# A change to a kernel

A Trainium2 kernel in raw Bass. Each change is traced through the code before it is run; then its result is given, and at the end why.

## The inputs

From the reference program:

~~~python
D_MODEL = 1024
BATCH = 1
SEQ = 256
DEPTH = 2
DEC_BATCH = 8
DEC_SEQ = 16
PAST_LEN = 256
CHUNK = 64
N_A = DEPTH // 2
N_B = DEPTH - N_A
GMLP_BLOCK = 128
D_GATE = 2 * D_MODEL
N_SG = 8
SG_W = D_GATE // N_SG
N_HEADS = 8
NOPE_DIM = 64
ROPE_DIM = 32
V_DIM = 64
Q_RANK = 384
KV_RANK = 256
ROPE_THETA = 10000.0
Q_BLOCK = 128
SCALE = (NOPE_DIM + ROPE_DIM) ** -0.5
N_EGROUPS = 4
EXPERTS_PER_GROUP = 4
N_EXPERTS = N_EGROUPS * EXPERTS_PER_GROUP
TOP_K = 2
D_EXPERT = 512
EPS = 1e-6
NEG = -1e30
kernel_name = 'yoco_gmlp_mla_hmoe_stream_step'
~~~

The reference program's inputs, by name, type and shape:

~~~text
x_prompt: float32 [1, 256, 1024]
x_sample: float32 [8, 16, 1024]
cache_ckv: float32 [8, 256, 256]
cache_krope: float32 [8, 256, 32]
norm_mix: float32 [2, 1024]
norm_ffn: float32 [2, 1024]
gm_w_in: float32 [1, 1024, 4096]
gm_b_in: float32 [1, 4096]
gm_ln_g: float32 [1, 2048]
gm_ln_b: float32 [1, 2048]
gm_w_s: float32 [1, 8, 128, 128]
gm_b_s: float32 [1, 8, 128]
gm_w_out: float32 [1, 2048, 1024]
gm_b_out: float32 [1, 1024]
kv_norm: float32 [1024]
w_dkv: float32 [1024, 288]
kv_a_norm: float32 [256]
k_rope_norm: float32 [32]
w_uk: float32 [256, 8, 64]
w_uv: float32 [256, 8, 64]
k_nope_norm: float32 [64]
w_dq: float32 [1, 1024, 384]
q_a_norm: float32 [1, 384]
w_uq: float32 [1, 384, 8, 96]
q_nope_norm: float32 [1, 64]
q_rope_norm: float32 [1, 32]
w_o: float32 [1, 512, 1024]
moe_w_group: float32 [2, 1024, 4]
moe_b_group: float32 [2, 4]
moe_w_expert: float32 [2, 1024, 16]
moe_b_expert: float32 [2, 16]
moe_w1: float32 [2, 16, 1024, 512]
moe_w3: float32 [2, 16, 1024, 512]
moe_w2: float32 [2, 16, 512, 1024]
~~~

## The kernel

This version passes the check below. Parts that the changes do not touch are left out, as marked.

~~~python
from contextlib import ExitStack
import numpy as np
import concourse.bass as bass
from concourse import mybir
ALU = mybir.AluOpType
ACT = mybir.ActivationFunctionType
AX = mybir.AxisListType
F32 = mybir.dt.float32
F32R = mybir.dt.float32r
I32 = mybir.dt.int32
U32 = mybir.dt.uint32
P = 128
TILES = 3
SAMPLE = 2
TOK = TILES * P
D = 1024
KD = D // P
# ... lines 18 to 21 left out
SEQ, DECB, DECS, PAST = 256, 8, 16, 256
CHUNK = 64
HEADS, NOPE, ROPE, VD = 8, 64, 32, 64
QK = NOPE + ROPE
QR, KVR = 384, 256
SCALE = QK ** -0.5
NG, EPG = 4, 4
NE = NG * EPG
DE = 512
KE = DE // P
EPS = 1e-6
BIG = 1e30
NEG = -1e30
SLOTS = 2 * TOK
CAP = 72
EXTRA = SLOTS // (CAP + 1)
ROWS = SLOTS + CAP
WCOL = 4096
N_IN, N_OUT = 8, 4
V_STORED, LAT_STORED = 16, 16 + 96
M_MOE = [N_IN + N_OUT, N_IN + N_OUT + 3 * NE]
C_ID, C_UP, C_ONE = 0, 128, 256
# ... lines 44 to 46 left out
C_IOTA = C_RANKW + 16
# ... lines 48 to 54 stand in the diff
    c[:, C_UP:C_UP + P] = np.triu(np.ones((P, P)), 1)
# ... lines 56 to 64 left out
    c[:, C_RANKW:C_RANKW + 16] = 32 - np.arange(16)
    c[:, C_IOTA:C_IOTA + 16] = np.arange(16)
    for x in range(2):
# ... lines 68 to 73 stand in the diff
    top = ExitStack()
    with top:
        def sem(name):
            return top.enter_context(nc.semaphore(name))
        def sb(name, shape, dt=F32, scope=top):
            return scope.enter_context(nc.sbuf_tensor(name, shape, dt))
        xrows = nc.dram_tensor("moe_xrows", (ROWS, D), F32, kind="Internal").ap()
        yrows = nc.dram_tensor("moe_yrows", (ROWS, D), F32, kind="Internal").ap()
        h = sb("h", [P, TILES, D])
        const = sb("const", [P, CONST_W])
        ident, upper, ones = const[:, C_ID:C_ID + P], const[:, C_UP:C_UP + P], const[:, C_ONE:C_ONE + P]
        with ExitStack() as before:
            raw = sb("raw", [P, 3, WCOL], F32, before)
        raw_lo = sb("raw_lo", [P, 3, WCOL], F32R)
        gain = sb("gain", [P, D])
# ... lines 89 to 94 stand in the diff
        dve_step, act_step = sem("dve_step"), sem("act_step")
        steps = {"dve": 0, "act": 0}
        def dve_link(v, ins):
            steps["dve"] += 1
            ins.then_inc(dve_step, 1)
            v.wait_ge(dve_step, steps["dve"])
        def act_link(a, ins):
            steps["act"] += 1
            ins.then_inc(act_step, 1)
            a.wait_ge(act_step, steps["act"])
# ... lines 105 to 128 left out
        def split_product(pe, m, outs, xh, xl, wh, wl, nk, halves, start=True, stop=True):
# ... lines 130 to 169 left out
        ld_const, ld_gain, ld_ws, ld_route = map(sem, ["ld_const", "ld_gain", "ld_ws", "ld_route"])
# ... lines 171 to 173 left out
        gm_xn, gm_xT, gm_xh, gm_xl = map(sem, ["gm_xn", "gm_xT", "gm_xh", "gm_xl"])
# ... lines 175 to 194 left out
        def gm_sync(sp):
# ... lines 196 to 203 left out
            for m in range(1, N_IN + N_OUT):
# ... lines 205 to 207 left out
                dst = raw_in(m % 2) if m < N_IN else raw_out(m % 2)
# ... lines 209 to 254 left out
        def gm_vector(v):
# ... lines 256 to 300 left out
            gate_pairs(v, 6)
# ... lines 302 to 307 stand in the diff
                else:
                    v.wait_ge(w_used, N_IN + N_OUT)
                nc.vector.tensor_tensor(h[:, t].rearrange("p (c n) -> p c n", c=2), h[:, t].rearrange("p (c n) -> p c n", c=2),
# ... lines 311 to 317 stand in the diff
            for p in (p0, p0 + 1):
# ... lines 319 to 350 left out
        def gm_scalar(a):
            a.wait_ge(ws_zeroed, 1)
            for t in range(TILES):
                a.wait_ge(ld_h[t], 16)
# ... lines 355 to 360 stand in the diff
            gm_split_h(a, 1)
# ... lines 362 to 410 left out
        def gm_tensor(pe):
# ... lines 412 to 423 left out
            def v_high(m, ks):
                wh, wl = views(m)
# ... lines 426 to 432 left out
            def v_low(m):
                wh, wl = views(m)
# ... lines 435 to 512 left out
            def out_high(m, j, t):
                wh, wl = views(m)
# ... lines 515 to 521 left out
            def out_low(m, j, t):
                wh, wl = views(m)
# ... lines 524 to 545 left out
        moe = ExitStack()
        w_hi = [sb(f"moe_wh{i}", [P, WCOL], F32R, moe) for i in range(2)]
# ... lines 548 to 556 left out
        w_lo = [raw_lo[:, 0, :], raw_lo[:, 1, :], raw_lo[:, 2, :], low3[:], low4[:], low5[:]]
# ... lines 558 to 563 left out
        rows = sb("moe_rows", [P, 4, D], F32, moe)
        NT = NG + NE
        logit = sb("rt_logit", [P, TILES, NT], F32, moe)
# ... lines 567 to 585 stand in the diff
        ovt = sb("rt_over_table", [P, 2 * EXTRA + 1], F32, moe)
        ovt_i = sb("rt_over_table_i", [P, 2 * EXTRA + 1], I32, moe)
        moe.close()
        xT_rows = [rows[:, 3], spare[:, 0], rows[:, 3]]
        y_rows = [rows[:, i] for i in range(4)] + [spare[:, i] for i in range(2)]
        BX, BA, BB, BH, BY, BR = 0, 2, 3, 4, 5, 7
# ... lines 592 to 597 stand in the diff
        silu_done, hid_done = sem("silu_done"), sem("hid_done")
        hT_done, hh_ready, hl_ready = sem("hT_done"), sem("hh_ready"), sem("hl_ready")
        y_out, y_stored, y_final = sem("y_out"), sem("y_stored"), sem("y_final")
        y_back, combined = [sem(f"y_back{t}") for t in range(TILES)], sem("combined")
        over = [{k: sem(f"over{l}_{k}") for k in ("w", "x", "pe", "act", "hid", "st")} for l in range(2)]
# ... lines 603 to 608 stand in the diff
        def w_in_expert(l, name, e):
            w = A[name][l, bass.ds(e, 1)]
            return w.rearrange("o (p k) n -> p (o k) n", p=P)
# ... lines 612 to 681 stand in the diff
            with sp.Fori(0, EXTRA) as i:
# ... lines 683 to 688 stand in the diff
                        sp.dma_start(moe_w_view(raw[:, slot, :], KE if slot == 2 else KD),
# ... lines 690 to 696 stand in the diff
                step(e, e % 2, e // 2)
            with eng.Fori(0, (NE - 4) // 2) as i:
# ... lines 699 to 701 left out
        def is_first(e):
            return isinstance(e, int) and e == 0
        def is_last(e):
            return isinstance(e, int) and e == NE - 1
        def moe_pool(g, l):
            if l == 0:
                g.dma_start(xrows[SLOTS:ROWS], A["x_prompt"][0, 0:CAP, :]).then_inc(pad_written, 16)
                g.wait_ge(gm_xn, 2 * TILES)
# ... lines 710 to 712 left out
                g.dma_start(gain[:], A["kv_norm"].rearrange("(a n) -> a n", a=1).partition_broadcast(P)).then_inc(ld_kvg, 16)
# ... lines 714 to 726 stand in the diff
            t_ = tmp[:, :, 0:n]
            w = const[:, C_RANKW:C_RANKW + n].unsqueeze(1).to_broadcast(shape)
            dve_link(v, nc.vector.tensor_reduce(value, x, AX.X, ALU.max))
            dve_link(v, nc.vector.tensor_tensor(t_, x, value.unsqueeze(2).to_broadcast(shape), ALU.is_equal))
            dve_link(v, nc.vector.tensor_tensor(t_, t_, w, ALU.mult))
            dve_link(v, nc.vector.tensor_reduce(key, t_, AX.X, ALU.max))
            dve_link(v, nc.vector.tensor_tensor(out, t_, key.unsqueeze(2).to_broadcast(shape), ALU.is_equal))
# ... lines 734 to 741 left out
        def route_vector(v, l):
            inverse_of_roots(v)
            for t in range(TILES):
# ... lines 745 to 796 stand in the diff
            dve_link(v, nc.vector.tensor_scalar(o[:, 1], c0, 0.0, None, ALU.is_gt))
            for n in range(1, (TOK - 1) // CAP):
# ... lines 799 to 804 left out
            nc.vector.tensor_copy(ovt[0:1, 2 * EXTRA:2 * EXTRA + 1], o[:, 2, NE - 1:NE]).then_inc(dve_step, 1)
# ... lines 806 to 817 left out
        def route_scalar(a, l):
            def square(t):
                a.wait_ge(h_mixed, TILES * l + t + 1)
                act_link(a, nc.scalar.activation(squares_junk[:], h[:, t], ACT.Square, accum_out=stat[:, 0, t:t + 1]))
            def xT_copy(t):
                n = TILES * l + t
                a.wait_ge(rt_xT, n + 1)
                if t == 2:
                    a.wait_ge(rt_logits, n - 1)
# ... lines 827 to 835 stand in the diff
                                 scale=1.0 / D).then_inc(rms_ready, 1)
# ... lines 837 to 839 left out
            a.wait_ge(rt_picked, 2 * l + 2)
            nc.scalar.activation(ex[:], ex[:], ACT.Exp).then_inc(rt_exp, 1)
        def route_tensor(pe, l):
# ... lines 843 to 850 left out
            def logits(t):
# ... lines 852 to 855 left out
                last.then_inc(rt_logits, 1)
# ... lines 857 to 859 left out
            transpose_rows(2)
# ... lines 861 to 879 stand in the diff
            return ps[:, BX:BX + 2, 0:4 * CAP].rearrange("p b (k t) -> p b k t", t=CAP)
        def x_part(x):
            return x[:].rearrange("p (b k) t -> p b k t", b=2)
        def moe_scalar(a, l):
            E0 = NE * l
            def x_high(e, par):
                a.wait_ge(xT_done, E0 + e + 1)
                nc.scalar.activation(x_part(xsplit[par][0]), x_banks(), ACT.Copy).then_inc(xh_ready, 1)
            def hidden_high(e):
                a.wait_ge(hT_done, E0 + e + 1)
                nc.scalar.activation(hth[:], ps[:, BH, 0:KE * CAP].rearrange("p (k t) -> p k t", t=CAP), ACT.Copy
# ... lines 891 to 899 stand in the diff
                at_least(a, hid_done, E0 + e)
                nc.scalar.activation(sil[:], ps[0:CAP, BA], ACT.Silu).then_inc(silu_done, 1)
                if not is_first(e):
                    hidden_high(e - 1)
# ... lines 904 to 909 stand in the diff
                    moe_split_h(a, l, 4, 1, 4, 0)
                else:
# ... lines 912 to 920 stand in the diff
            with a.Fori(0, EXTRA) as i:
                with a.If(n_over > i):
                    a.wait_ge(s["pe"], 4 * i + 1)
                    nc.scalar.activation(rows[:, 1, 0:KD * CAP].rearrange("p (b k t) -> p b k t", b=2, t=CAP), x_banks(),
                                         ACT.Copy).then_inc(s["act"], 1)
# ... lines 926 to 928 left out
                    nc.scalar.activation(rows[:, 3, 0:KE * CAP], ps[:, BH, 0:KE * CAP], ACT.Copy).then_inc(s["act"], 1)
                    a.wait_ge(s["pe"], 4 * i + 4)
                    nc.scalar.activation(rows[0:CAP, 2].rearrange("p (b n) -> p b n", b=2), ps[0:CAP, BY:BY + 2],
                                         ACT.Copy).then_inc(s["act"], 1)
        def moe_vector(v, l):
            E0 = NE * l
            def x_low(e, par):
                v.wait_ge(xh_ready, E0 + e + 1)
                nc.vector.tensor_tensor(x_part(xsplit[par][1]), x_banks(), x_part(xsplit[par][0]).bitcast(F32),
                                        ALU.subtract).then_inc(xl_ready, 1)
            def hidden_low(e):
                v.wait_ge(hh_ready, E0 + e + 1)
# ... lines 941 to 946 stand in the diff
                    hidden_low(e - 1)
                moe_split_l(v, l, *([3, 0, 3] if is_first(e) else [3 * e + 2, 2, 5 if par else 2]))
                v.wait_ge(w_used, M_MOE[l] + (2 if is_first(e) else 3 * e + 1))
                v.wait_ge(silu_done, E0 + e + 1)
# ... lines 951 to 976 left out
# ... lines 977 to 990 stand in the diff
            def transpose_hidden(e):
                pe.wait_ge(hid_done, E0 + e + 1)
                at_least(pe, hl_ready, E0 + e)
                for k in range(KE):
# ... lines 995 to 1007 stand in the diff
                at_least(pe, silu_done, E0 + e)
                product_x(e, par, *([0, 0, 0] if f else [3 * e - 1, 2, 2 if par else 5]), BA).then_inc(w_used, 1)
                if not f:
# ... lines 1011 to 1017 stand in the diff
# ... lines 1018 to 1050 left out
        at = ExitStack()
        KC = 2 * P
# ... lines 1053 to 1056 left out
        krT = sb("at_krT", [QK, DECB + 1, KC], F32, at)
        rinv = sb("at_rinv", [P, DECB, KALL], F32, at)
        qa = sb("at_qa", [P, 2, DECB, HEADS * DECS], F32, at)
        sqT = qa[:].rearrange("p s b n -> p s (b n)")
        pcT = sb("at_pcT", [P, 2, HEADS, DECB, DECS], F32, at)
        wukT = pcT[0:QK].rearrange("p s h b q -> p (s h b q)").rearrange("p (h n) -> p h n", h=HEADS)
        gain2 = sb("at_gain", [P, D], F32, at)
        work = sb("at_work", [P, 4, D], F32, at)
        c_sb = sb("at_c", [P, TILES, KVR + ROPE], F32, at)
        q_sb = sb("at_q", [P, TILES, HEADS, QK], F32, at)
        kr = sb("at_krope", [P, TILES, ROPE], F32, at)
        rot = raw[:, 2, WCOL - 2 * 24 * 16:].rearrange("p (i n c) -> p i n c", i=2, c=ROPE // 2)
        g_kva, g_kr = sb("at_g_kva", [P, KVR], F32, at), sb("at_g_kr", [P, ROPE], F32, at)
# ... lines 1070 to 1081 left out
        cTn = sb("at_cTn", [P, 2, P], F32, at)
        q_words = q_sb[:].rearrange("p t h n -> p (t h n)")
        s_sb = q_words[:, 0:2 * KALL].rearrange("p (a k) -> p a k", a=2)
        psT = q_words[:, 2 * KALL:4 * KALL].rearrange("p (a k) -> p a k", a=2)
        sst = sb("at_sample_stat", [P, 2, 3], F32, at)
        oT = sb("at_oT", [P, 4, TOK], F32, at)
        rmax = sb("at_rmax", [P, HEADS], F32, at)
        rsum = sb("at_rsum", [P, HEADS], F32, at)
        at.close()
        p_sb = work[:, 0:2].rearrange("p a n -> p (a n)")
# ... lines 1092 to 1101 left out
        ld_at2 = sem("ld_at2")
# ... lines 1103 to 1110 stand in the diff
        sm_o, pads_zeroed = sem("sm_o"), sem("pads_zeroed")
        at_xn, at_xT, at_xc, at_proj, at_projc = map(sem, ["at_xn", "at_xTd", "at_xc", "at_proj", "at_projc"])
# ... lines 1113 to 1120 left out
        at_y = sem("at_y")
# ... lines 1122 to 1128 left out
        def load_cached(sp, half):
            n = slice(8 * half, 8 * half + 8)
            sp.dma_start(cst[:, n, 0:KVR], A["cache_ckv"].rearrange("b (t p) r -> p (b t) r", p=P)[:, n]
                         ).then_inc(ld_cache[half], 16)
# ... lines 1133 to 1140 stand in the diff
            sp.dma_start(w_dkv, A["w_dkv"].rearrange("(k p) n -> p k n", p=P)).then_inc(ld_at, 16)
# ... lines 1142 to 1170 left out
        def scale_rows(v, x, a, b, st, gain_row=None):
            y = x[:, :, a:b]
            shape = [P, x.shape[1], b - a]
# ... lines 1174 to 1192 left out
        def at_vector(v):
# ... lines 1194 to 1238 left out
            shape = [P, TILES, HEADS, 16]
# ... lines 1240 to 1244 left out
            nc.vector.tensor_scalar(new_rinv[:], ps[:, 7, 0:P], 1.0 / NOPE, EPS, ALU.mult, ALU.add).then_inc(nw_rinv, 1)
# ... lines 1246 to 1257 left out
            nc.vector.tensor_copy(oT[0:VD, :, SEQ:], o3[0:VD, :, 0]).then_inc(at_o, 1)
# ... lines 1259 to 1267 stand in the diff
        def mean_squares(v, half):
            v.wait_ge(ch_ssq, 4 * half + 4)
            nc.vector.tensor_scalar(rinv[:, 4 * half:4 * half + 4, 0:KC], ps[:, 6:8].rearrange("p b (x k) -> p (b x) k", x=2),
                                    1.0 / NOPE, EPS, ALU.mult, ALU.add).then_inc(ch_rms, 1)
# ... lines 1272 to 1340 left out
        def at_scalar(a):
# ... lines 1342 to 1363 left out
            for t in range(TILES):
# ... lines 1365 to 1373 left out
                nc.scalar.activation(c_sb[:, t], ps[:, 4, 0:KVR + ROPE], ACT.Copy).then_inc(at_projc, 1)
                nc.scalar.activation(cq_sb[:, t], ps[:, 5, 0:QR], ACT.Copy).then_inc(at_projc, 1)
# ... lines 1376 to 1380 left out
            for t in range(TILES):
# ... lines 1382 to 1384 left out
                nc.scalar.activation(cqT[:], ps[:, 6, 0:QR].rearrange("p (k t) -> p k t", k=3), ACT.Copy).then_inc(at_cqTc, 1)
                a.wait_ge(at_qd, t + 1)
                nc.scalar.activation(q_sb[:, t].rearrange("p (b h) n -> p b (h n)", b=2), ps[:, 4:6, 0:QR], ACT.Copy
# ... lines 1388 to 1398 stand in the diff
                if t < SAMPLE:
                    nc.scalar.activation(qT[:, t].rearrange("p h n -> p (h n)"), src, ACT.Copy,
# ... lines 1401 to 1405 left out
            a.wait_ge(nw_rinv, 1)
            nc.scalar.activation(new_rinv[:], new_rinv[:], ACT.Sqrt).then_inc(sq_ready, 1)
# ... lines 1408 to 1465 left out
        def at_tensor(pe):
# ... lines 1467 to 1473 left out
            def turn_cache(b):
                if b:
                    pe.wait_ge(ch_c, 2 * b)
                for i in range(2):
                    row = cst[:, 2 * b + i]
# ... lines 1479 to 1552 left out
            pe.wait_ge(at_qc, TILES)
# ... lines 1554 to 1568 stand in the diff
            pe.wait_ge(at_qn, 1)
# ... lines 1570 to 1642 left out
            pe.wait_ge(sm_pcc, DECB)
# ... lines 1644 to 1651 left out
            for t in range(TILES):
                for c in range(2):
# ... lines 1654 to 1660 stand in the diff
                for k in range(2):
                    last = nc.tensor.transpose(ps[:, 0, k * P:(k + 1) * P], c_sb[:, n, k * P:(k + 1) * P], ident)
# ... lines 1663 to 1734 left out
def kernel(**inputs):
# ... lines 1736 to 1741 left out
    for name in _INS:
        a = _np.ascontiguousarray(inputs[name])
        arrays[f"in_{name}_dram"] = a
        ins[name] = nc.dram_tensor(f"in_{name}_dram", a.shape, _mybir.dt.from_np(a.dtype), kind="ExternalInput").ap()
    arrays["in_const_dram"] = constants()
    ins["const"] = nc.dram_tensor("in_const_dram", (P, CONST_W), _mybir.dt.float32, kind="ExternalInput").ap()
    for i, (shape, dtype) in enumerate(_OUTS):
# ... lines 1749 to 1753 left out
~~~

## The check

Each version is built for the chip and then run in the instruction-level simulator with its race detector on. The run must end, and the outputs must be finite and agree with the reference within bounds. A version can fail by a data race, a semaphore race, a deadlock, NaN or inf, wrong values, a read of memory that it has not written, or a refusal by the build. The simulator fills memory that was never written with NaN and refuses most reads of bytes that still belong to an earlier tile.

## Change 1, to the kernel above

~~~diff
--- before.py
+++ after.py
@@ -48,7 +48,8 @@
 C_HEADS = C_IOTA + 16
 C_OWN = C_HEADS + 224
 C_EPS = C_OWN + 240
-CONST_W = C_EPS + 1
+C_SLOT = C_EPS + 1
+CONST_W = C_SLOT + CAP
 def constants():
     c = np.zeros((P, CONST_W), np.float32)
     c[:, C_ID:C_ID + P] = np.eye(P)
@@ -68,6 +69,7 @@
         c[NOPE * x:NOPE * (x + 1), C_HEADS + 96 + DECS * x:C_HEADS + 96 + DECS * (x + 1)] = 1.0
     c[:, C_OWN:C_EPS] = NEG
     c[:, C_EPS] = EPS
+    c[:, C_SLOT:C_SLOT + CAP] = np.arange(1, CAP + 1)
     c[:, C_OWN + P - DECS:C_OWN + P] = 0.0
     return c
 def build(nc, A, O):
@@ -89,6 +91,7 @@
         stat = sb("stat", [P, 2, 4])
         wroute = sb("wroute", [P, 2, KD, NG + NE])
         broute = sb("broute", [P, 2, NG + NE])
+        sums = sb("rt_sums", [P, 2 * P], F32R)
         ps = top.enter_context(nc.psum_tensor("ps", [P, 8, 512], F32))
         raw_loaded = [sem(f"raw_loaded{i}") for i in range(6)]
         wh_ready, wl_ready, w_used = sem("wh_ready"), sem("wl_ready"), sem("w_used")
@@ -302,6 +305,7 @@
             for m in range(N_IN + 1, N_IN + N_OUT):
                 gm_split_l(v, m)
             moe_split_l(v, 0, 0, 0, 0)
+            nc.vector.memset(picked[:, TILES].bitcast(F32), 0.0).then_inc(gm_xn, 1)
             for t in range(TILES):
                 if t < TILES - 1:
                     v.wait_ge(part_done, 12 + t + 1)
@@ -311,7 +315,7 @@
                                         ps[:, 2 * t:2 * t + 2], ALU.add).then_inc(h_mixed, 1)
                 weigh_rows(v, 0, t)
         def gm_xl_part(v, t):
-            v.wait_ge(gm_xh, t + 1)
+            v.wait_ge(gm_xh, t + 2)
             nc.vector.tensor_tensor(xtl[:, :, t * P:(t + 1) * P], ps[:, 2 * t:2 * t + 2].rearrange("p b (k t) -> p (b k) t", t=P),
                                     xth[:, :, t * P:(t + 1) * P].bitcast(F32), ALU.subtract).then_inc(gm_xl, 1)
         def gate_pairs(v, p0):
@@ -355,6 +359,8 @@
                 act_link(a, nc.scalar.activation(squares[:, 0:D], h[:, t], ACT.Square, accum_out=stat[:, 0, t:t + 1]))
                 nc.scalar.activation(stat[:, 1, t:t + 1], stat[:, 0, t:t + 1], ACT.Sqrt, bias=gmst[:, 19:20],
                                      scale=1.0 / D).then_inc(rms_ready, 1)
+            a.wait_ge(ld_const, 32)
+            nc.scalar.activation(sums[:], const[:, C_UP:C_UP + 2 * P], ACT.Copy).then_inc(gm_xh, 1)
             for t in range(TILES):
                 gm_xh_part(a, t)
             gm_split_h(a, 0)
@@ -567,19 +573,23 @@
         gsel = sb("rt_group", [P, TILES, NG], F32, moe)
         pen = sb("rt_penalty", [P, TILES, NG], F32, moe)
         lem = sb("rt_in_group", [P, TILES, NE], F32, moe)
-        pick = [sb(f"rt_pick{i}", [P, TILES, NE], F32, moe) for i in range(2)]
+        pick = sb("rt_pick", [P, 2, TILES, NE], F32, moe)
         tmp = sb("rt_tmp", [P, TILES, NE], F32, moe)
         best = sb("rt_best", [P, 6, TILES], F32, moe)
         ex = sb("rt_exp", [P, TILES, NG + 1], F32, moe)
         wts = sb("rt_weight", [P, 2, TILES], F32, moe)
-        picked = sb("rt_picked", [P, TILES, NE], F32, moe)
+        picked = sb("rt_picked", [P, TILES + 1, NE], F32R, moe)
+        spot = sb("rt_spot", [P, TILES, NE], F32, moe)
+        both = sb("rt_both", [P, 2, TILES, NE], F32, moe)
         rank = sb("rt_rank", [P, TILES + 1, NE], F32, moe)
         cat = sb("rt_counts", [P, 2 * NE], F32, moe)
         first = sb("rt_first", [P, 2 * NE], F32, moe)
-        dst = sb("rt_dst", [P, TILES, 2], F32, moe)
+        dst = sb("rt_dst", [P, 2 * TILES], F32, moe)
         dst_i = sb("rt_dst_i", [P, TILES * 2], U32, moe)
         first_i = sb("rt_first_i", [P, NE], I32, moe)
-        squares_junk = sb("rt_squares", [P, D], F32, moe)
+        with ExitStack() as before:
+            squares_junk = sb("rt_squares", [P, D], F32, before)
+        hot = sb("rt_hot", [P, 2, TILES, CAP], F32, moe)
         ov = sb("rt_over", [P, 4, NE], F32, moe)
         ovb = sb("rt_over_block", [P, EXTRA, NE], F32, moe)
         ovb2 = sb("rt_over_block2", [P, EXTRA, NE], F32, moe)
@@ -592,6 +602,7 @@
         pad_written = sem("pad_written")
         rt_xn, rt_xT, rt_xTc, rt_logits = sem("rt_xn"), sem("rt_xT"), sem("rt_xTc"), sem("rt_logits")
         rt_exp, rt_picked, rt_rank = sem("rt_expd"), sem("rt_pickd"), sem("rt_rankd")
+        rt_hot = sem("rt_hotd")
         rt_dst, rt_table, scattered = sem("rt_dstd"), sem("rt_table"), sem("scattered")
         x_loaded = [sem("x_loaded0"), sem("x_loaded1")]
         xT_done, xh_ready, xl_ready = sem("xT_done"), sem("xh_ready"), sem("xl_ready")
@@ -603,6 +614,7 @@
         def at_least(eng, s, n):
             if not isinstance(n, int) or n > 0:
                 eng.wait_ge(s, n)
+        SLOT = [[2, 3, 4, 5, 0, 1], [0, 3, 4, 5, 1, 2]]
         RAW_BASE = [N_IN // 2 + N_OUT // 2] * 2 + [1] + [0] * 3
         def raw_count(l, slot, q):
             return RAW_BASE[slot] + NE // 2 * l + q + 1
@@ -612,70 +624,46 @@
         def moe_w_view(w, nk):
             return w.rearrange("p (k n) -> p k n", k=nk)
         def moe_sync(sp, l):
-            m0, E0 = M_MOE[l], NE * l
+            m0, E0, S = M_MOE[l], NE * l, SLOT[l]
             def load(name, e, j, slot):
                 if not (isinstance(j, int) and j < 6):
                     sp.wait_ge(w_used, m0 + j - 5)
                 sp.dma_start(moe_w_view(w_raw[slot], KE if name == "moe_w2" else KD),
                              w_in_expert(l, name, e)).then_inc(raw_loaded[slot], 16)
-            def load_x(e, par):
-                row = sp.value_load(first_i[0:1, bass.ds(e, 1)], min_val=0, max_val=SLOTS)
-                if not (isinstance(e, int) and e < 2):
-                    at_least(sp, xT_done, E0 + e - 1)
-                sp.dma_start(rows[0:CAP, par, :], xrows[bass.ds(row, CAP), :]).then_inc(x_loaded[par], 16)
-            def store_y(e, par):
-                row = sp.value_load(first_i[0:1, bass.ds(e, 1)], min_val=0, max_val=SLOTS)
-                at_least(sp, y_stored, 16 * (E0 + e))
-                if isinstance(e, int):
-                    sp.wait_ge(y_out, E0 + e + 1)
-                sp.dma_start(yrows[bass.ds(row, CAP), :], rows[0:CAP, 2 + par, :]).then_inc(y_stored, 16)
             if l == 0:
                 sp.wait_ge(utl_ready, PAIRS)
-                load("moe_w1", 1, 2, 2)
-                load("moe_w3", 1, 3, 3)
+                load("moe_w1", 0, 0, S[0])
+                load("moe_w3", 0, 1, S[1])
                 sp.wait_ge(stored, V_STORED)
-                load("moe_w2", 0, 4, 4)
-                load("moe_w1", 2, 5, 5)
+                load("moe_w1", 1, 2, S[2])
+                load("moe_w3", 1, 3, S[3])
                 sp.wait_ge(w_used, m0 - 1)
-                load("moe_w1", 0, 0, 0)
+                load("moe_w2", 0, 4, S[4])
                 sp.wait_ge(w_used, m0)
-                load("moe_w3", 0, 1, 1)
+                load("moe_w1", 2, 5, S[5])
             else:
                 sp.wait_ge(at_proj, TILES)
-                load("moe_w1", 0, 0, 0)
+                load("moe_w1", 0, 0, S[0])
                 sp.wait_ge(sm_o, 1)
-                load("moe_w3", 0, 1, 1)
-                load("moe_w3", 1, 3, 3)
-                load("moe_w2", 0, 4, 4)
-                load("moe_w1", 2, 5, 5)
-                sp.wait_ge(at_y, 1)
-                load("moe_w1", 1, 2, 2)
-            sp.wait_ge(scattered, 16 * 2 * TILES * (l + 1))
-            sp.wait_ge(pad_written, 16)
-            load_x(0, 0)
-            load_x(1, 1)
+                load("moe_w3", 0, 1, S[1])
+                load("moe_w1", 1, 2, S[2])
+                load("moe_w3", 1, 3, S[3])
+                load("moe_w2", 0, 4, S[4])
+                sp.wait_ge(at_y, TILES)
+                load("moe_w1", 2, 5, S[5])
             def of_expert(e, par):
                 if not (isinstance(e, int) and e == 2):
-                    load("moe_w1", e, 3 * e - 1, 2 if par else 5)
-                load_x(e, par)
-                load("moe_w3", e, 3 * e, 3 if par else 0)
-                load("moe_w2", e - 1, 3 * e + 1, 4 if par else 1)
-                if not (isinstance(e, int) and e < 4):
-                    store_y(e - 4, par)
+                    load("moe_w1", e, 3 * e - 1, S[2 if par else 5])
+                load("moe_w3", e, 3 * e, S[3 if par else 0])
+                load("moe_w2", e - 1, 3 * e + 1, S[4 if par else 1])
             for e in range(2, 5):
                 of_expert(e, e % 2)
             with sp.Fori(0, (NE - 6) // 2) as i:
                 of_expert(2 * i + 5, 1)
                 of_expert(2 * i + 6, 0)
             of_expert(NE - 1, 1)
-            load("moe_w2", NE - 1, 3 * NE - 1, 5)
-            for e in range(NE - 4, NE):
-                store_y(e, e % 2)
-            if l == 0:
-                load_cache(sp)
+            load("moe_w2", NE - 1, 3 * NE - 1, S[5])
             s = over[l]
-            sp.wait_ge(y_stored, 16 * (E0 + NE))
-            sp.wait_ge(wl_ready, m0 + 3 * NE)
             sp.wait_ge(rt_table, l + 1)
             n_over = sp.value_load(ovt_i[0:1, 2 * EXTRA:2 * EXTRA + 1], min_val=0, max_val=EXTRA)
             sp.sem_inc(s["st"], 16)
@@ -683,6 +671,8 @@
                 with sp.If(n_over > i):
                     e = sp.value_load(ovt_i[0:1, bass.ds(i, 1)], min_val=0, max_val=NE - 1)
                     row = sp.value_load(ovt_i[0:1, bass.ds(i + EXTRA, 1)], min_val=0, max_val=SLOTS)
+                    sp.wait_ge(y_stored, 16 * (E0 + NE))
+                    sp.wait_ge(w_used, m0 + 3 * NE)
                     at_least(sp, s["st"], 16 * i + 16)
                     sp.dma_start(rows[0:CAP, 0, :], xrows[bass.ds(row, CAP), :]).then_inc(s["x"], 16)
                     for slot, name in enumerate(("moe_w1", "moe_w3", "moe_w2")):
@@ -690,7 +680,10 @@
                                      w_in_expert(l, name, e)).then_inc(s["w"], 16)
                     at_least(sp, s["act"], 4 * i + 4)
                     sp.dma_start(yrows[bass.ds(row, CAP), :], rows[0:CAP, 2, :]).then_inc(s["st"], 16)
+            if l == 0:
+                load_cache(sp)
             at_least(sp, s["st"], 16 * n_over + 16)
+            sp.wait_ge(y_stored, 16 * (E0 + NE))
             sp.sem_inc(y_final, 1)
         def experts(eng, step):
             for e in range(3):
@@ -714,13 +707,24 @@
             g.wait_ge(rt_dst, l + 1)
             for t in range(TILES):
                 for k in range(2):
-                    g.indirect_dma_start(xrows[0:SLOTS], bass.IndirectOffsetOnAxis(ap=dst_i[:, 2 * t + k:2 * t + k + 1], axis=0),
+                    g.indirect_dma_start(xrows[0:SLOTS], bass.IndirectOffsetOnAxis(ap=dst_i[:, TILES * k + t:TILES * k + t + 1], axis=0),
                                          rows[:, t], None).then_inc(scattered, 16)
+            g.wait_ge(scattered, 16 * 2 * TILES * (l + 1))
+            g.wait_ge(pad_written, 16)
+            def load_x(e, par):
+                row = g.value_load(first_i[0:1, bass.ds(e, 1)], min_val=0, max_val=SLOTS)
+                g.wait_ge(xT_done, NE * l + (2 if isinstance(e, int) and e == 2 else e - 1))
+                g.dma_start(rows[0:CAP, par, :], xrows[bass.ds(row, CAP), :]).then_inc(x_loaded[par], 16)
+            for e in range(2, 4):
+                load_x(e, e % 2)
+            with g.Fori(0, NE // 2 - 2) as i:
+                load_x(2 * i + 4, 0)
+                load_x(2 * i + 5, 1)
             g.wait_ge(y_final, l + 1)
             for t in range(TILES):
                 for k in range(2):
                     g.indirect_dma_start(y_rows[2 * t + k], None, yrows[0:SLOTS],
-                                         bass.IndirectOffsetOnAxis(ap=dst_i[:, 2 * t + k:2 * t + k + 1], axis=0)
+                                         bass.IndirectOffsetOnAxis(ap=dst_i[:, TILES * k + t:TILES * k + t + 1], axis=0)
                                          ).then_inc(y_back[t], 16)
         def first_max(v, x, n, out, value, key):
             shape = [P, TILES, n]
@@ -745,52 +749,57 @@
                 v.wait_ge(rt_xT, TILES * l + t + 1)
                 dve_link(v, nc.vector.tensor_scalar(rows[:, t], rows[:, t], stat[:, 1, t:t + 1], None, ALU.mult))
             v.wait_ge(ld_route, 16 * 8)
-            v.wait_ge(rt_logits, TILES * (l + 1))
-            for t in range(TILES):
+            for t in range(TILES):
+                v.wait_ge(rt_logits, TILES * l + t + 1)
                 dve_link(v, nc.vector.scalar_tensor_tensor(logit[:, t], ps[:, BR, 32 * t:32 * t + NT], stat[:, 1, t:t + 1],
                                                            broute[:, l, :], ALU.mult, ALU.add))
             lg, le = logit[:, :, 0:NG], logit[:, :, NG:NT]
             first_max(v, lg, NG, gsel[:], best[:, 0], best[:, 1])
-            dve_link(v, nc.vector.tensor_tensor(ex[:, :, 0:NG], lg, best[:, 0].unsqueeze(2).to_broadcast([P, TILES, NG]),
-                                                ALU.subtract))
             dve_link(v, nc.vector.tensor_scalar(pen[:], gsel[:], BIG, -BIG, ALU.mult, ALU.add))
             shape4 = [P, TILES, NG, EPG]
             lem4 = lem[:].rearrange("p t (g j) -> p t g j", g=NG)
             dve_link(v, nc.vector.tensor_tensor(lem4, le.rearrange("p t (g j) -> p t g j", g=NG),
-                                                gsel[:].unsqueeze(3).to_broadcast(shape4), ALU.mult))
-            dve_link(v, nc.vector.tensor_tensor(lem4, lem4, pen[:].unsqueeze(3).to_broadcast(shape4), ALU.add))
-            first_max(v, lem[:], NE, pick[0][:], best[:, 2], best[:, 3])
-            dve_link(v, nc.vector.scalar_tensor_tensor(lem[:], pick[0][:], -2 * BIG, lem[:], ALU.mult, ALU.add))
-            first_max(v, lem[:], NE, pick[1][:], best[:, 4], best[:, 5])
-            nc.vector.tensor_tensor(picked[:], pick[0][:], pick[1][:], ALU.add).then_inc(rt_picked, 1)
+                                                pen[:].unsqueeze(3).to_broadcast(shape4), ALU.add))
+            first_max(v, lem[:], NE, pick[:, 0], best[:, 2], best[:, 3])
+            dve_link(v, nc.vector.scalar_tensor_tensor(lem[:], pick[:, 0], -2 * BIG, lem[:], ALU.mult, ALU.add))
+            first_max(v, lem[:], NE, pick[:, 1], best[:, 4], best[:, 5])
+            nc.vector.tensor_tensor(picked[:, 0:TILES], pick[:, 0], pick[:, 1], ALU.add).then_inc(rt_picked, 1)
+            dve_link(v, nc.vector.tensor_tensor(ex[:, :, 0:NG], lg, best[:, 0].unsqueeze(2).to_broadcast([P, TILES, NG]),
+                                                ALU.subtract))
             nc.vector.tensor_tensor(ex[:, :, NG], best[:, 4], best[:, 2], ALU.subtract).then_inc(rt_picked, 1)
-            moe_split_l(v, l, *([1, 1, 1] if l == 0 else [2, 2, 2]))
             v.wait_ge(rt_rank, l + 1)
             dve_link(v, nc.vector.tensor_copy(rank[:], ps[:, BR, 128:192].rearrange("p (t e) -> p t e", e=NE)))
+            dve_link(v, nc.vector.scalar_tensor_tensor(spot[:], rank[:, 0:TILES], 1.0, picked[:, 0:TILES].bitcast(F32),
+                                                       ALU.add, ALU.mult))
+            expert_hot(v, 0)
             count = rank[:, TILES]
             dve_link(v, nc.vector.tensor_scalar(cat[:, 0:NE], count, float(CAP), None, ALU.min))
-            dve_link(v, nc.vector.tensor_tensor(cat[:, NE:], count, cat[:, 0:NE], ALU.subtract))
+            dve_link(v, nc.vector.tensor_scalar(cat[:, NE:], count, -float(CAP), 0.0, ALU.add, ALU.max))
             dve_link(v, nc.vector.tensor_tensor_scan(first[:], ones[:, 0:2 * NE], cat[:], 0.0, ALU.mult, ALU.add))
             dve_link(v, nc.vector.tensor_tensor(first[:], first[:], cat[:], ALU.subtract))
             shape = [P, TILES, NE]
-            dve_link(v, nc.vector.tensor_tensor(ov[:, 0], first[:, NE:], first[:, 0:NE], ALU.subtract))
-            dve_link(v, nc.vector.tensor_scalar(ov[:, 0], ov[:, 0], -float(CAP), None, ALU.add))
-            dve_link(v, nc.vector.tensor_scalar(tmp[:], rank[:, 0:TILES], float(CAP), None, ALU.is_ge))
-            dve_link(v, nc.vector.tensor_tensor(tmp[:], tmp[:], ov[:, 0:1].to_broadcast(shape), ALU.mult))
+            dve_link(v, nc.vector.scalar_tensor_tensor(ov[:, 0], first[:, NE:], -float(CAP), first[:, 0:NE], ALU.add, ALU.subtract))
+            dve_link(v, nc.vector.scalar_tensor_tensor(tmp[:], rank[:, 0:TILES], float(CAP), ov[:, 0:1].to_broadcast(shape),
+                                                       ALU.is_ge, ALU.mult))
             dve_link(v, nc.vector.tensor_tensor(tmp[:], tmp[:], rank[:, 0:TILES], ALU.add))
             dve_link(v, nc.vector.tensor_tensor(tmp[:], tmp[:], first[:, 0:NE].unsqueeze(1).to_broadcast(shape), ALU.add))
             for k in range(2):
-                dve_link(v, nc.vector.tensor_tensor(lem[:], pick[k][:], tmp[:], ALU.mult))
-                dve_link(v, nc.vector.tensor_reduce(dst[:, :, k], lem[:], AX.X, ALU.add))
+                steps["dve"] += 1
+                nc.vector.tensor_tensor(both[:, k], pick[:, k], tmp[:], ALU.mult).then_inc(dve_step, 1)
+            v.wait_ge(dve_step, steps["dve"])
+            dve_link(v, nc.vector.tensor_reduce(dst[:], both[:].rearrange("p k t e -> p (k t) e"), AX.X, ALU.add))
             dve_link(v, nc.vector.tensor_copy(first_i[:], first[:, 0:NE]))
-            nc.vector.tensor_copy(dst_i[:], dst[:].rearrange("p t k -> p (t k)")).then_inc(rt_dst, 1)
+            nc.vector.tensor_copy(dst_i[:], dst[:]).then_inc(rt_dst, 1)
+            expert_hot(v, 1)
             v.wait_ge(rt_exp, l + 1)
             dve_link(v, nc.vector.tensor_reduce(best[:, 0], ex[:, :, 0:NG], AX.X, ALU.add))
             dve_link(v, nc.vector.scalar_tensor_tensor(best[:, 1], ex[:, :, NG], 1.0, best[:, 0], ALU.add, ALU.mult))
             dve_link(v, nc.vector.reciprocal(wts[:, 0], best[:, 1]))
             dve_link(v, nc.vector.tensor_tensor(wts[:, 1], ex[:, :, NG], wts[:, 0], ALU.mult))
-            if l == 0:
-                moe_split_l(v, 0, 2, 2, 2)
+        def expert_hot(v, e):
+            shape = [P, TILES, CAP]
+            nc.vector.tensor_tensor(hot[:, e], const[:, C_SLOT:C_SLOT + CAP].unsqueeze(1).to_broadcast(shape),
+                                    spot[:, :, e].unsqueeze(2).to_broadcast(shape), ALU.is_equal).then_inc(rt_hot, 1)
         def table_vector(v):
             o = ov[0:1]
             c0 = cat[0:1, NE:]
@@ -827,9 +836,9 @@
                 nc.scalar.activation(xT_rows[t].rearrange("p (b n) -> p b n", b=2), ps[:, 2 * t:2 * t + 2], ACT.Copy
                                      ).then_inc(rt_xTc, 1)
             square(0)
+            square(1)
             xT_copy(0)
             xT_copy(1)
-            square(1)
             square(2)
             xT_copy(2)
             nc.scalar.activation(stat[:, 1, 0:TILES], stat[:, 0, 0:TILES], ACT.Sqrt, bias=const[:, C_EPS:C_EPS + 1],
@@ -861,19 +870,23 @@
             logits(1)
             logits(2)
             pe.wait_ge(rt_picked, 2 * l + 1)
-            for t in range(TILES + 1):
-                for s in range(min(t + 1, TILES)):
-                    last = nc.tensor.matmul(ps[:, BR, 128 + t * NE:128 + (t + 1) * NE], upper if s == t else ones,
-                                            picked[:, s], start=s == 0, stop=s == min(t, TILES - 1))
+            for s in range(TILES + 1):
+                if s == 0:
+                    last = nc.tensor.matmul(ps[:, BR, 128:192], sums[:, 0:P], picked[:], start=True, stop=False)
+                else:
+                    last = nc.tensor.matmul(ps[:, BR, 128 + s * NE:192], sums[:, P:], picked[:, 0:TILES + 1 - s], start=False,
+                                            stop=s == TILES)
             last.then_inc(rt_rank, 1)
-        def moe_split_h(a, l, j, hi, slot, q):
+        def moe_split_h(a, l, j, hi, r, q):
+            slot = SLOT[l][r]
             a.wait_ge(raw_loaded[slot], 16 * raw_count(l, slot, q))
             if isinstance(j, int) and j < 3:
                 a.wait_ge(w_used, M_MOE[l] - (1 if l == 0 and j == 0 else 0))
             else:
                 a.wait_ge(w_used, M_MOE[l] + j - 2)
             nc.scalar.activation(w_hi[hi][:], w_raw[slot], ACT.Copy).then_inc(wh_ready, 1)
-        def moe_split_l(v, l, j, hi, slot):
+        def moe_split_l(v, l, j, hi, r):
+            slot = SLOT[l][r]
             v.wait_ge(wh_ready, M_MOE[l] + j + 2)
             nc.vector.tensor_tensor(w_lo[slot], w_raw[slot], w_hi[hi][:].bitcast(F32), ALU.subtract).then_inc(wl_ready, 1)
         def x_banks():
@@ -891,9 +904,16 @@
                                      ).then_inc(hh_ready, 1)
             def y_copy(e, par):
                 a.wait_ge(w_used, M_MOE[l] + (3 * NE if is_last(e) else 3 * e + 5))
+                if is_first(e):
+                    a.wait_ge(scattered, 16 * 2 * TILES * (l + 1))
                 at_least(a, y_stored, 16 * (E0 + e - 1))
                 nc.scalar.activation(rows[0:CAP, 2 + par].rearrange("p (b n) -> p b n", b=2), ps[0:CAP, BY:BY + 2],
                                      ACT.Copy).then_inc(y_out, 1)
+            def store_y(e, par):
+                row = a.value_load(first_i[0:1, bass.ds(e, 1)], min_val=0, max_val=SLOTS)
+                at_least(a, y_stored, 16 * (E0 + e))
+                a.wait_ge(y_out, E0 + e + 1)
+                a.dma_start(yrows[bass.ds(row, CAP), :], rows[0:CAP, 2 + par, :]).then_inc(y_stored, 16)
             x_high(0, 0)
             def step(e, par, m):
                 a.wait_ge(w_used, M_MOE[l] + (1 if is_first(e) else 3 * e))
@@ -904,6 +924,7 @@
                 moe_split_h(a, l, *([3, 0, 3, 0] if is_first(e) else [3 * e + 2, 2, 5 if par else 2, m]))
                 if is_last(e):
                     y_copy(e - 1, 1 - par)
+                    store_y(e - 1, 1 - par)
                     return
                 x_high(e + 1, 1 - par)
                 if is_first(e):
@@ -912,9 +933,12 @@
                     moe_split_h(a, l, 3 * e + 3, 0, 0 if par else 3, m + par)
                     y_copy(e - 1, 1 - par)
                     moe_split_h(a, l, 3 * e + 4, 1, 1 if par else 4, m + par)
+                    store_y(e - 1, 1 - par)
+            a.wait_ge(rt_dst, l + 1)
             experts(a, step)
             hidden_high(NE - 1)
             y_copy(NE - 1, 1)
+            store_y(NE - 1, 1)
             a.wait_ge(rt_table, l + 1)
             n_over = a.value_load(ovt_i[0:1, 2 * EXTRA:2 * EXTRA + 1], min_val=0, max_val=EXTRA)
             s = over[l]
@@ -941,6 +965,9 @@
                 nc.vector.tensor_tensor(htl[:], ps[:, BH, 0:KE * CAP].rearrange("p (k t) -> p k t", t=CAP),
                                         hth[:].bitcast(F32), ALU.subtract).then_inc(hl_ready, 1)
             x_low(0, 0)
+            if l == 0:
+                moe_split_l(v, 0, 1, 1, 1)
+            moe_split_l(v, l, 2, 2, 2)
             table_vector(v)
             def step(e, par, m):
                 if not is_first(e):
@@ -977,14 +1004,14 @@
         def moe_tensor(pe, l):
             E0, m0 = NE * l, M_MOE[l]
             def transpose_x(e, par):
-                pe.wait_ge(x_loaded[par], 8 * (E0 + e - par) + 16)
+                pe.wait_ge(x_loaded[par], 112 * l + 8 * (e - par))
                 at_least(pe, xl_ready, E0 + e)
                 for k in range(KD):
                     last = nc.tensor.transpose(ps[:, BX + k // 4, (k % 4) * CAP:(k % 4 + 1) * CAP],
                                                rows[0:CAP, par, k * P:(k + 1) * P], ident[0:CAP, 0:CAP])
                 last.then_inc(xT_done, 1)
-            def product_x(e, par, j, hi, slot, bank):
-                wh, wl = moe_w_view(w_hi[hi][:], KD), moe_w_view(w_lo[slot], KD)
+            def product_x(e, par, j, hi, r, bank):
+                wh, wl = moe_w_view(w_hi[hi][:], KD), moe_w_view(w_lo[SLOT[l][r]], KD)
                 xh, xl = xsplit[par]
                 return split_product(pe, m0 + j, [[ps[0:CAP, bank]]], lambda t, k: xh[:, k], lambda t, k: xl[:, k],
                                      wh, wl, KD, 1)
@@ -995,13 +1022,21 @@
                     last = nc.tensor.transpose(ps[:, BH, k * CAP:(k + 1) * CAP], hid[:, k * P:(k + 1) * P],
                                                ident[0:CAP, 0:CAP])
                 last.then_inc(hT_done, 1)
-            def product_y(e, j, hi, slot):
+            def product_y(e, j, hi, r):
                 pe.wait_ge(hl_ready, E0 + e + 1)
                 at_least(pe, y_out, E0 + e)
-                wh, wl = moe_w_view(w_hi[hi][:], KE), moe_w_view(w_lo[slot], KE)
+                wh, wl = moe_w_view(w_hi[hi][:], KE), moe_w_view(w_lo[SLOT[l][r]], KE)
                 split_product(pe, m0 + j, [[ps[0:CAP, BY], ps[0:CAP, BY + 1]]], lambda t, k: hth[:, k],
                               lambda t, k: htl[:, k], wh, wl, KE, 2).then_inc(w_used, 1)
-            transpose_x(0, 0)
+            def gather_x(e):
+                pe.wait_ge(rt_hot, 2 * l + e + 1)
+                at_least(pe, xl_ready, E0 + e)
+                for k in range(KD):
+                    for t in range(TILES):
+                        last = nc.tensor.matmul(ps[:, BX + k // 4, (k % 4) * CAP:(k % 4 + 1) * CAP], rows[:, t, k * P:(k + 1) * P],
+                                                hot[:, e, t], start=t == 0, stop=t == TILES - 1)
+                last.then_inc(xT_done, 1)
+            gather_x(0)
             def step(e, par, m):
                 f = is_first(e)
                 pe.wait_ge(xl_ready, E0 + e + 1)
@@ -1011,7 +1046,9 @@
                     transpose_hidden(e - 1)
                 at_least(pe, hid_done, E0 + e)
                 product_x(e, par, *([1, 1, 1] if f else [3 * e, 0, 3 if par else 0]), BB).then_inc(w_used, 1)
-                if not is_last(e):
+                if f:
+                    gather_x(1)
+                elif not is_last(e):
                     transpose_x(e + 1, 1 - par)
                 if not f:
                     product_y(e - 1, 3 * e + 1, 1, 4 if par else 1)
@@ -1103,8 +1140,8 @@
         ld_cache = [sem("ld_cache0"), sem("ld_cache1")]
         uk_T, uk_Tc, ch_T, ch_c, ch_K, ch_sq, ch_ssq, ch_rms, ch_rinv = map(
             sem, ["uk_T", "uk_Tc", "ch_T", "ch_cd", "ch_K", "ch_sqd", "ch_ssq", "ch_rmsd", "ch_rinvd"])
-        nw_T, nw_Tc, nw_K, nw_sq, nw_ssq, nw_rinv, sq_ready = map(
-            sem, ["nw_T", "nw_Tc", "nw_K", "nw_sqd", "nw_ssq", "nw_rinvd", "sq_readyd"])
+        nw_product, nw_copy, nw_ssq, nw_rinv, sq_ready = map(
+            sem, ["nw_product", "nw_copy", "nw_ssq", "nw_rinvd", "sq_readyd"])
         qa_done, qa_copied = sem("qa_done"), sem("qa_copied")
         sm_s, sm_step, sm_max, sm_exp, sm_rsum, sm_p, sm_pT, sm_pTc, sm_pc, sm_pcc = map(
             sem, ["sm_s", "sm_step", "sm_maxd", "sm_expd", "sm_rsum", "sm_p", "sm_pT", "sm_pTc", "sm_pc", "sm_pcc"])
@@ -1133,8 +1170,10 @@
             sp.dma_start(cst[:, n, KVR:], A["cache_krope"].rearrange("b (t p) r -> p (b t) r", p=P)[:, n]
                          ).then_inc(ld_cache[half], 16)
         def load_cache(sp):
+            sp.wait_ge(w_used, M_MOE[0] + 3 * NE - 1)
+            load_cached(sp, 0)
+            sp.wait_ge(w_used, M_MOE[0] + 3 * NE)
             sp.dma_start(w_uk[:], A["w_uk"].rearrange("(k p) h n -> p k (h n)", p=P)).then_inc(ld_cache[0], 16)
-            load_cached(sp, 0)
         def at_sync(sp):
             for t in range(TILES):
                 sp.wait_ge(y_back[t], 32)
@@ -1259,9 +1298,9 @@
             nc.vector.tensor_copy(oT[VD:P, :, SEQ:], o3[VD:P, :, 1]).then_inc(at_o, 1)
             moe_split_l(v, 1, 0, 0, 0)
             moe_split_l(v, 1, 1, 1, 1)
-            v.wait_ge(at_y, 1)
             v.wait_ge(stored, LAT_STORED)
             for t in range(TILES):
+                v.wait_ge(at_y, t + 1)
                 nc.vector.tensor_tensor(h[:, t].rearrange("p (c n) -> p c n", c=2), h[:, t].rearrange("p (c n) -> p c n", c=2),
                                         ps[:, 2 * t:2 * t + 2], ALU.add).then_inc(h_mixed, 1)
                 weigh_rows(v, 1, t)
@@ -1388,11 +1427,11 @@
                                      ).then_inc(at_qc, 1)
             root(a, ast[:, 10:58])
             key_tiles(a)
-            a.wait_ge(nw_T, 1)
-            nc.scalar.activation(cTn[:].rearrange("p s k -> p (s k)"), ps[:, 6, 0:2 * P], ACT.Copy).then_inc(nw_Tc, 1)
-            nc.scalar.activation(krT[NOPE:QK, DECB, 0:P], ps[NOPE:QK, 6, 2 * P:3 * P], ACT.Copy).then_inc(nw_Tc, 1)
-            a.wait_ge(nw_K, 1)
-            nc.scalar.activation(sqT[:, 0, 0:512], ps[:, 3], ACT.Square).then_inc(nw_sq, 1)
+            a.wait_ge(nw_product, 1)
+            nc.scalar.activation(cTn[:].rearrange("p s k -> p (s k)"), ps[:, 6, 0:2 * P], ACT.Copy).then_inc(nw_copy, 1)
+            nc.scalar.activation(krT[NOPE:QK, DECB, 0:P], ps[NOPE:QK, 6, 2 * P:3 * P], ACT.Copy).then_inc(nw_copy, 1)
+            a.wait_ge(nw_product, 2)
+            nc.scalar.activation(sqT[:, 0, 0:512], ps[:, 3], ACT.Square).then_inc(nw_copy, 1)
             for t in range(TILES):
                 a.wait_ge(at_qT, t + 1)
                 src = ps[0:QK, 0:2].rearrange("p c n -> p (c n)")
@@ -1554,15 +1593,15 @@
             expand(pe)
             for s in range(2):
                 nc.tensor.transpose(ps[:, 6, s * P:(s + 1) * P], c_sb[:, SAMPLE, s * P:(s + 1) * P], ident)
-            nc.tensor.transpose(ps[0:QK, 6, 2 * P:3 * P], c_sb[:, SAMPLE, KVR - NOPE:], ident).then_inc(nw_T, 1)
-            pe.wait_ge(nw_Tc, 2)
+            nc.tensor.transpose(ps[0:QK, 6, 2 * P:3 * P], c_sb[:, SAMPLE, KVR - NOPE:], ident).then_inc(nw_product, 1)
+            pe.wait_ge(nw_copy, 2)
             pe.wait_ge(at_v, NEW)
             for hp in range(4):
                 for s in range(2):
                     last = nc.tensor.matmul(ps[:, 3, hp * P:(hp + 1) * P], w_uk[:, s, hp * P:(hp + 1) * P], cTn[:, s],
                                             start=s == 0, stop=s == 1)
-            last.then_inc(nw_K, 1)
-            pe.wait_ge(nw_sq, 1)
+            last.then_inc(nw_product, 1)
+            pe.wait_ge(nw_copy, 3)
             for hp in range(4):
                 last = nc.tensor.matmul(ps[:, 7, 0:P], head_sums(hp), sqT[:, 0, hp * P:(hp + 1) * P], start=hp == 0, stop=hp == 3)
             last.then_inc(nw_ssq, 1)
@@ -1654,7 +1693,7 @@
                     for k in range(4):
                         last = nc.tensor.matmul(ps[:, 2 * t + c], oT[:, k, t * P:(t + 1) * P],
                                                 w_o[:, k, c * 512:c * 512 + 512], start=k == 0, stop=k == 3)
-            last.then_inc(at_y, 1)
+                last.then_inc(at_y, 1)
         def expand(pe):
             def turn(n):
                 at_least(pe, at_cTc, n)
~~~

### Trace

**Step 1. Hunks in order.**
- `C_SLOT` widens `const` by 72 words holding 1..72.
- `sums` is a new F32R [P, 256].
- `picked[:, TILES]` gets a memset with an increment on `gm_xn`. The `sums` copy increments `gm_xh`, so `gm_xl_part` waits t + 2.
- `pick`, `picked`, `spot`, `both`, `dst` and `hot` are new or reshaped. `squares_junk` moves to a closed scope.
- `rt_hot` and the per-layer `SLOT` map are added, and the weight loads are renamed by role.
- `load_x` moves to the Pool queue and `store_y` to the Activation queue. `load_cache` moves behind the overflow loop.
- Routing: `rt_logits` is waited per tile, and there are fewer operations and new rank matmuls in bank `BR` = 7.
- `gather_x` feeds experts 0 and 1. The `x_loaded` counts change.
- `at_y` counts per tile. The `nw_*` semaphores are merged.

**Step 2. Constants and space.** `c[:, C_SLOT:...]` is written before `const` is loaded. `hot` takes 2·3·72·4 = 1728 bytes. With `ov` 256, two blocks of 640 and two tables of 84, the total is 3432, below the 4096 of the junk tensor that they now overlie. The growth elsewhere is about 2 KiB. Act fills the junk before `rms_ready`, and the DVE writes `hot` and `ov` only after `inverse_of_roots`. That overlay is ordered.

**Step 3. Slots.** Does the permutation break the load counts? `raw` closes before `raw_lo` is allocated, so low slots 0 to 2 are in place over the raw ones. Layer 0 loads slots 2, 3, then 4, 5, then 0, then 1, behind the same waits that those slots had. Each role gets 48/6 = 8 loads, which is `NE // 2`, so `raw_count` holds for any permutation. In layer 1, slot 0 follows `at_proj`, slots 3, 4, 5 and 1 follow `sm_o`, and slot 2 follows all of `at_y`. Each slot keeps its old guard.

**Step 4. x rows.** Pool loads e = 2, 3, then six trips with 4/5 up to 14/15. That is seven per parity, 112 per layer. The PE waits 16 at e = 2 and e = 3, and 112 at e = 15. In layer 1 it waits 112 + 16 at e = 2. Load 2 overwrites `rows[:, 0]` after `xT_done` reaches 2, when both gathers have ended. Load 4 waits for 3, which is `transpose_x(2)`. Pool also waits for all six scatters, so their source and `xrows` are settled.

**Step 5. y rows.** `y_copy(0)` writes `rows[:, 2]`, which the gathers and scatters read. It waits for `w_used` base + 5, past `gather_x(1)` in PE order, and for `scattered`. Copy e waits for e − 1 stores, so store e − 2 has freed its buffer. Store e waits for e earlier stores and for its own `y_out`, which keeps the overlapping 72-row writes in order. `first_i` is covered by `a.wait_ge(rt_dst, l + 1)`. The overflow path waits for all stores and all weights before it writes `rows[:, 0]` or `raw`.

**Step 6. `load_cache`.** The first load waits for base + 47, and only product 47, on `w_hi[2]`, may still run. `w_uk` waits for base + 48. The allocation of `cst` is left out. With `cst` first in the scope, half of it is 8·288·4 = 9216 bytes, which would fit in `w_hi[0]`, freed by then.

**Step 7. Routing arithmetic.** The s = 0 matmul gives every block `upper`ᵀ·picked[t]. s = 1 adds picked 0, 1, 2 to blocks 1, 2, 3. s = 2 adds 0, 1 to blocks 2, 3, and s = 3 adds 0 to block 3. Only s = 0 has the start flag, which suits the Trainium skill's PSUM page: one `first_mm`, then adds where bits are set. Block 3 needs picked[3] = 0. The memset is issued once, and whether an attention tensor overlies it before layer 1 depends on left-out sizes. `spot` = rank + 1 for picked experts and 0 otherwise, so it matches 1..72 exactly. `le + pen` leaves the chosen group's logits unchanged. `max(count − 72, 0)` equals the old difference.

**Step 8. `gm_xh`, `ld_const`, `gm_xn`.** `sums` comes first on Act, so tile t is now count t + 2, as `gm_xl_part` says. Any PE wait on `gm_xh`, and the second 16 of `ld_const`, are in left-out lines. No printed line contradicts them.

**Step 9. The per-tile logits read.** Formerly the DVE waited for `rt_logits` ≥ 3(l + 1) before any read of `BR`. Now the t = 0 trip waits for 3l + 1 and reads `ps[:, BR, 0:20]`. Can the PE still be writing that bank? It issues `logits(1)` and `logits(2)` afterwards, whose results are read from `ps[:, BR, 32:52]` and `ps[:, BR, 64:84]`. These are the same 2 KiB bank and all four quadrants. The PSUM page says a TensorE write with a VectorE read in one bank × quadrant is a collision even at disjoint columns.

Does another wait close it? The DVE has waited for `rt_xT` 3 and `rms_ready`. Act issues that root after `xT_copy(2)`, which needs only `rt_logits` ≥ n − 1, that is 1 in layer 0. So `logits(0)` has finished, while `logits(2)` can start only once `xT_copy(2)` is done, about when the root runs. The three DVE row multiplications wait for `rt_xT`, not for `rt_logits`. They give the PE time but no order. The same holds at t = 1 against `logits(2)`. In layer 1 the first wait is 4 and the PE's last increment is 6, so the gap repeats. No printed semaphore orders `logits(2)` before the first two reads.

**Step 10. The rest.** `at_y` per tile is different: tile t uses banks 2t and 2t + 1, disjoint from the next tile's, and slot 2 waits for all three. The `nw` counts run 2 then 3 on `nw_copy`, and 1 then 2 on `nw_product`, each from one engine. The late weight splits wait on `wh_ready` counts that Act reaches independently, so no cycle appears.

**Step 11. Weighing.** The one printed ordering that disappears without a substitute is bank 7 between `logits(1)`/`logits(2)` and the DVE's reads. It is unordered on every schedule, although the likely timing separates the accesses, so a detector that needs real overlap could miss it. The left-out counts (`ld_const`, `gm_xh`) and the single memset rank lower. The forecast is a data race in the form of a PSUM bank conflict on `BR`.

Verdict before the run: it fails with a data race (chance of passing: 36 in 100).

### Result

The version failed with a data race.

~~~text
PsumBankConflict: PSUM bank conflict (core 0): DVE READ(ps) and the earlier PE WRITE(ps) both use PSUM bank 7, partitions 0-31, and nothing orders them: the earlier instruction is PE instruction #1097 and engine DVE is only synchronized with PE instructions through #1081.
Prior Instruction I-4094 :  PE Matmult out=[dt.float32@ps_set+3648:[[4096, 128], [1, 20]]] in=[dt.float32@wroute_set+140:[[320, 128], [1, 20]], dt.float32@moe_rows_set+3968:[[4096, 128], [1, 128]]] start_tensor_calc=False stop_tensor_calc=True tile_size=(128, 128) tile_position=(0, 0)  update:S[rt_logits]++1
Current Instruction I-1997 : DVE TensorScalarPtr wait:S[rt_logits]>=1 out=[dt.float32@rt_logit_set:[[60, 128], [1, 20]]] in=[dt.float32@ps_set+3584:[[4096, 128], [1, 20]], dt.float32@stat_set+4:[[8, 128], [1, 1]], dt.float32@broute_set:[[40, 128], [1, 20]]] op0=AluOpType.mult reverse0=False op1=AluOpType.add reverse1=False apply_transpose=False is_tensor_scalar_addr=False is_scalar_tensor_tensor=True is_tensor_tensor_scan=False negate_second_output=False  update:S[dve_step]++1
~~~

## Trying a fix

Step 9 found it: the DVE read at `ps_set+3584` waits for `rt_logits` ≥ 1, while PE #1097 writes bank 7 at +3648, which is `logits(2)`; the DVE is synchronized only through #1081. All three reads need the full layer count first.

~~~diff
--- before.py
+++ after.py
@@ -750,6 +750,6 @@
                 dve_link(v, nc.vector.tensor_scalar(rows[:, t], rows[:, t], stat[:, 1, t:t + 1], None, ALU.mult))
             v.wait_ge(ld_route, 16 * 8)
-            for t in range(TILES):
-                v.wait_ge(rt_logits, TILES * l + t + 1)
+            v.wait_ge(rt_logits, TILES * (l + 1))
+            for t in range(TILES):
                 dve_link(v, nc.vector.scalar_tensor_tensor(logit[:, t], ps[:, BR, 32 * t:32 * t + NT], stat[:, 1, t:t + 1],
                                                            broute[:, l, :], ALU.mult, ALU.add))
~~~

The wait for 3, and for 6 in layer 1, puts every `logits` write to bank 7 before the first DVE read. The PE needs Act's copies for those products, not the logit reads, so no cycle appears. No space or count changes. The per-tile `at_y` reads use separate banks and stay. What remains is a hidden second fault, chiefly `picked[:, TILES]` being overlaid before layer 1, or a left-out count; both look less likely than a pass. Chance of passing: 80 in 100.

The patched version failed with a data race.

~~~text
RaceCondition: Single-core race (core 0)
WRITE(rt_squares) without proper synchronization with prior op READ(at_oT) which is PE instruction #3045, but this WRITE is only synchronized with PE instructions through #3039.
Prior Instruction I-5530 :  PE Matmult out=[dt.float32@ps_set+1536:[[4096, 128], [1, 512]]] in=[dt.float32@raw_set+9728:[[12288, 128], [1, 512]], dt.float32@at_oT_set+512:[[1536, 128], [1, 128]]] start_tensor_calc=False stop_tensor_calc=False tile_size=(128, 128) tile_position=(0, 0) 
Current Instruction I-1450 : ACT Activation wait:S[h_mixed]>=4 out=[dt.float32@rt_squares_set:[[1024, 128], [1, 1024]], dt.float32@stat_set:[[8, 128], [1, 1]]] in=[dt.float32@h_set:[[3072, 128], [1, 1024]], 0, 1, 0] func=ActivationFunctionType.Square  update:S[act_step]++1
Prior Instruction Traceback:
  File
~~~

### A second try, on top of the first

The bank-7 conflict is gone; a fault it hid now shows. In layer 1 Act's first square writes `rt_squares` after `h_mixed` ≥ 4 and is synchronized with PE only through #3039. PE #3045 still reads `at_oT` at +512 = 384 + 128, k = 1 of tile 1, and the two tensors share bytes. `last.then_inc(at_y, 1)` per tile set this off: DVE now raises `h_mixed` after tile 0 alone. Act must wait for all three `at_y` counts; waiting there keeps DVE's per-tile reads. `rows[:, 0:3]` ends over 1536 words below the junk, clear of `oT`. The same overlay has a second victim: `picked[:, TILES]` lies just below `rt_squares`, so attention tensors likely overwrite its single memset. Layer 1 must zero it again, after `rt_logits`.

~~~diff
--- before.py
+++ after.py
@@ -751,4 +751,6 @@
             v.wait_ge(ld_route, 16 * 8)
             v.wait_ge(rt_logits, TILES * (l + 1))
+            if l == 1:
+                dve_link(v, nc.vector.memset(picked[:, TILES].bitcast(F32), 0.0))
             for t in range(TILES):
                 dve_link(v, nc.vector.scalar_tensor_tensor(logit[:, t], ps[:, BR, 32 * t:32 * t + NT], stat[:, 1, t:t + 1],
@@ -826,4 +828,6 @@
             nc.vector.tensor_copy(ovt_i[0:1, :], ovt[0:1, :]).then_inc(rt_table, 1)
         def route_scalar(a, l):
+            if l == 1:
+                a.wait_ge(at_y, TILES)
             def square(t):
                 a.wait_ge(h_mixed, TILES * l + t + 1)
~~~

With `at_y` at 3 every PE read of `oT` has ended before Act's square, and those products need nothing from the square, so no cycle appears. The new memset is ordered like the neighbouring `logit` and `lem` writes, and `dve_link` completes it before `rt_picked`. Remaining risk is another attention overlay reached early by the renamed slots or the moved `hot`, or a fault in the reordered layer 1 queues. A pass is more likely than not. Chance of passing: 77 in 100.

The patched version passed the check.

The pass confirms that both reported conflicts are ordered in the simulator; the patched version was not run on a chip. It cures them, giving up the per-tile `rt_logits` wait and Act's overlap with the later `at_y` products. "Act must wait" is too strong: separating `oT` from the junk would also serve. The second memset rests on the left-out layout and was not tested alone.

## Why change 1 failed

The Trainium skill's PSUM page states the rule of the first fault: a TensorE write and a VectorE read in one bank × quadrant at the same time collide even at disjoint columns. The wait for `TILES * (l + 1)` before the loop protected these reads. For the second, a tensor's bytes may be reused only after the last read of the earlier tensor there; the single `at_y` increment had ensured that.

On a chip nothing prevents the overlap. The skill page gives `PSUM_COLLISION`, status 1004 and mostly wrong reader data when it happens. How often it would happen is not run.

The trace in hindsight. The forecast was right, by the right cause. Step 9 decided it: it found the weakened wait, the shared bank and the missing order against `logits(2)`.

Step 11 goes too far when it calls bank 7 the one printed ordering that disappears. The per-tile `at_y` removes another, which the second run showed. Step 10 weighed that change only by PSUM banks and weight slot 2, not by which layer 1 tensors overlie `oT`.

Steps 6, 7 and 8 rested partly on left-out lines: the place of `cst`, what overlies `picked`, and the counts of `gm_xh` and `ld_const`. Step 8 heads itself with `gm_xn` but does not test the added increment against the printed Pool wait `g.wait_ge(gm_xn, 2 * TILES)`. The patched version keeps that increment and passed.

Step 7's doubt about the single memset is not settled by the runs. The patched version zeroes `picked[:, TILES]` again in layer 1, but no run had the two waits without that memset. A stale block there remains a likely further fault of the failing version.

To carry over. When one wait for all tiles is split into a wait per tile, check whether the tiles share a PSUM bank and quadrants. Disjoint columns do not make it safe to read one tile while the PE may still write the next. Check also what the later waits inherited from the old one: a tensor that overlies an operand of any tile may be written only after the last read of the bytes that it shares with that operand.
